# A change to a kernel

A Trainium2 kernel in raw Bass. Each change is traced through the code before it is run; then its result is given, and at the end why.

## The inputs

From the reference program:

~~~python
D_MODEL = 2048
BATCH = 1
SEQ = 256
DEPTH = 2
PLE_DIM = 256
RET_WIDTH = D_MODEL // 2
RET_HEADS = 4
RET_HEAD_DIM = RET_WIDTH // RET_HEADS
RET_CHUNK = 128
RET_ROT_BASE = 10000.0
ATT_HEAD_DIM = 64
ATT_WIDTH = D_MODEL - RET_WIDTH
ATT_HEADS = ATT_WIDTH // ATT_HEAD_DIM
ATT_KV_HEADS = ATT_HEADS // 8
KV_WIDTH = ATT_KV_HEADS * ATT_HEAD_DIM
WINDOW = 128
ROPE_THETA = 10000.0
MIX_WIDTH = RET_WIDTH + ATT_WIDTH
SPLIT_SIZES = [RET_WIDTH, RET_WIDTH, RET_WIDTH, RET_WIDTH, ATT_WIDTH, KV_WIDTH, KV_WIDTH]
IN_WIDTH = sum(SPLIT_SIZES)
SPLIT_POINTS = np.cumsum(SPLIT_SIZES)[:-1].tolist()
D_FF = 5632
CONV_WIDTH = 3
LN_EPS = 1e-5
GN_EPS = 1e-6
DEEPNORM_ALPHA = (2 * DEPTH) ** 0.25
DEEPNORM_BETA = (8 * DEPTH) ** -0.25
kernel_name = "hybrid_retention_swa_sink_deepnorm"
F32 = jnp.float32
~~~

The reference program's inputs, by name, type and shape:

~~~text
x: float32 [1, 256, 2048]
p: float32 [2, 1, 256, 256]
positions: int32 [1, 256]
w_in: float32 [2, 2048, 5376]
w_out: float32 [2, 2048, 2048]
ret_norm_g: float32 [2, 1024]
ret_norm_b: float32 [2, 1024]
attn_sinks: float32 [2, 16]
ln1_g: float32 [2, 2048]
ln1_b: float32 [2, 2048]
w_ffn_up: float32 [2, 2048, 11264]
ffn_conv_w: float32 [2, 3, 11264]
ffn_conv_b: float32 [2, 11264]
w_ffn_down: float32 [2, 5632, 2048]
ln2_g: float32 [2, 2048]
ln2_b: float32 [2, 2048]
w_ple_gate: float32 [2, 2048, 2048]
b_ple_gate: float32 [2, 2048]
w_ple_proj: float32 [2, 256, 2048]
~~~

## The kernel

This version passes the check below. Parts that the changes do not touch are left out, as marked.

~~~python
from contextlib import ExitStack, contextmanager
import numpy as np
import concourse.bass as bass
from concourse import mybir
F32 = mybir.dt.float32
F32R = mybir.dt.float32r
I32 = mybir.dt.int32
ALU = mybir.AluOpType
ACT = mybir.ActivationFunctionType
AX_X = mybir.AxisListType.X
P = 128
D_MODEL, SEQ, DEPTH, PLE_DIM = 2048, 256, 2, 256
D_FF = 5632
M = SEQ // P
KD = D_MODEL // P
RET_HEADS, RET_DIM = 4, 256
RET_WIDTH = RET_HEADS * RET_DIM
ATT_HEADS, ATT_KV, ATT_DIM = 16, 2, 64
ATT_WIDTH = ATT_HEADS * ATT_DIM
RQ, RK, RV, RG, AQ = (n * RET_WIDTH for n in range(5))
AK = AQ + ATT_WIDTH
# ... lines 22 to 24 left out
ALPHA = float((2 * DEPTH) ** 0.25)
LN_EPS, GN_EPS = 1e-5, 1e-6
MASKED = -3.0e38
PANEL = 2048
SLOTS = 4
BANK = 512
FF_GROUP = 4
FF_GROUPS = D_FF // P // FF_GROUP
KFF = D_FF // P
HALF_PANELS = 4
KV_AT, KV_PANELS = HALF_PANELS, 2
OUT_PANELS = KD
PLE_PANELS = PLE_DIM // P
UP_BODY = 8
GATE_GROUPS = D_MODEL // BANK
# ... lines 40 to 45 left out
OUT_AT = made(IN_HALVES - 1)
GATE_AT = OUT_AT + OUT_PANELS
PLE_AT = GATE_AT + GATE_PANELS
UP_AT = PLE_AT + PLE_PANELS
DOWN_AT = UP_AT + FF_GROUPS * UP_BODY
PANELS = DOWN_AT + KFF
# ... lines 52 to 55 left out
BANKS_MADE = 2 * 7
# ... lines 57 to 83 left out
def unit(s, stage):
    n, odd = divmod(s - UNIT_START - stage, 2)
    return n if not odd and 0 <= n < UNITS else None
def layered(l, per_layer, n):
    return l * per_layer + n
class Chain:
    def __init__(self, eng, sem):
        self.eng, self.sem, self.base, self.n = eng, sem, 0, 0
# ... lines 92 to 118 left out
def build(nc, a, out):
    with ExitStack() as ctx:
        def sb(name, shape, dt=F32):
            return ctx.enter_context(nc.sbuf_tensor(name, shape, dt))
        def sem(name):
            return ctx.enter_context(nc.semaphore(name))
        xt = sb("xt", [P, M, D_MODEL])
# ... lines 126 to 129 left out
        w_hi = sb("w_hi", [P, SLOTS, PANEL], F32R)
        w_lo_at = nc.sbuf_base
        w_lo = sb("w_lo", [P, SLOTS, PANEL], F32R)
        raw = nc.alloc_sbuf_tensor_at("raw", [P, SLOTS, PANEL], F32, offset=w_lo_at)
        vec = sb("vec", [P, 2, D_MODEL])
        scratch = sb("scratch", [P, 6656])
# ... lines 136 to 142 left out
        small = sb("small", [P, 128])
        ln_cols = sb("ln_cols", [P, 4, DEPTH, KD])
# ... lines 145 to 159 left out
        scoresT = [proj[:, 0, 512 * h:512 * h + 384] for h in range(RET_HEADS)]
        attT = proj[:, :, AQ:AK].rearrange("p m (c t) -> p c m t", t=P)
        gate_sums = work[:, 4096:8192].rearrange("p (m c) -> p m c", m=M)
        ret_y = scratch[:, 0:2048].rearrange("p (m c) -> p m c", m=M)
        ret_sig = proj[:, 1, 0:2 * RET_WIDTH].rearrange("p (m c) -> p m c", m=M)
        x1_sin, x2_sin = vec[:, 1, 0:512], vec[:, 1, 512:1024]
        decay = vec[:, 1, 1024:].rearrange("p (h b t) -> p h b t", h=RET_HEADS, b=2)
        ple_bias = scratch[:, 0:2048]
        z = scratch[:, 2048:3072].rearrange("p (u c t) -> p u c t", u=2, c=4)
        tmp = [scratch[:, 4096:5120], scratch[:, 5120:6144]]
        summed = scratch[:, 0:1024].rearrange("p (c t) -> p c t", t=SEQ)
        x_lo_part = scratch[:, 1024:2048].rearrange("p (c t) -> p c t", t=SEQ)
        conv_rows = scratch[:, 4096:4608].rearrange("p (k c) -> p k c", k=4)
        conv = scratch[:, 6144:6144 + 4 * 2 * KFF].rearrange("p (k c) -> p k c", k=4)
        ln_stats = small[:, 0:48].rearrange("p (m n s) -> p m n s", m=M, n=4)
        ln_moments = small[:, 96:100].rearrange("p (m s) -> p m s", m=M)
# ... lines 176 to 182 stand in the diff
        row_max = [small[:, 54 + 4 * u:58 + 4 * u] for u in range(2)]
        neg_max = [small[:, 62 + 4 * u:66 + 4 * u] for u in range(2)]
        sink_gap = [small[:, 70 + 4 * u:74 + 4 * u] for u in range(2)]
        row_sum = [small[:, 78 + 4 * u:82 + 4 * u] for u in range(2)]
        conv_group = small[:, 0:32].rearrange("p (k h c) -> p k h c", k=4, h=2)
        ps = ctx.enter_context(nc.psum_tensor("ps", [P, 8, BANK], F32))
        raw_arrived = [sem(f"raw_arrived{s}") for s in range(SLOTS)]
        hi_split = sem("hi_split")
        panels_split = sem("panels_split")
        panels_used = sem("panels_used")
        banks_made = sem("banks_made")
        x_loaded = [sem(f"x_loaded{m}") for m in range(M)]
        ident_loaded = sem("ident_loaded")
        consts_loaded = sem("consts_loaded")
        freq_loaded = sem("freq_loaded")
        p_loaded = sem("p_loaded")
# ... lines 199 to 202 left out
        conv_loaded = sem("conv_loaded")
# ... lines 204 to 225 left out
        probsT_done = sem("probsT_done")
        probsT_copied = sem("probsT_copied")
        att_done = sem("att_done")
        att_copied = sem("att_copied")
        att_hi = sem("att_hi")
        att_lo = sem("att_lo")
        ret_scores_done = sem("ret_scores_done")
        ret_scores_masked = sem("ret_scores_masked")
        ret_done = sem("ret_done")
        ret_copied = sem("ret_copied")
        ret_var = sem("ret_var")
        ret_std = sem("ret_std")
        ret_sigmoid = sem("ret_sigmoid")
        ret_gated = [sem(f"ret_gated{pair}") for pair in range(2)]
        ret_transposed = sem("ret_transposed")
        ret_hi = sem("ret_hi")
# ... lines 242 to 247 stand in the diff
        ln_normed = [sem(f"ln_normed{m}") for m in range(M)]
        x_applied = sem("x_applied")
        out_ready = sem("out_ready")
        gate_taken = sem("gate_taken")
        ple_made = sem("ple_made")
        ple_taken = sem("ple_taken")
        conv_transposed = sem("conv_transposed")
        conv_copied = sem("conv_copied")
        conv_begun = sem("conv_begun")
        conv_group_set = sem("conv_group_set")
        x_lo_copied = sem("x_lo_copied")
        gate_summed = sem("gate_summed")
        up_summed = sem("up_summed")
        gate_conv = sem("gate_conv")
        gate_sigmoid = sem("gate_sigmoid")
# ... lines 263 to 288 left out
        def _(sp):
            def load(l, at, i, step, src, shape):
                s = at % SLOTS
                k, w = shape
                sp.wait_ge(panels_used, layered(l, PANELS, at + 1) + i * step)
                stand_alone(sp)
                sp.dma_start(raw[:, s, :].rearrange("p (k w) -> p k w", k=k),
                             src.rearrange("(k p) w -> p k w", p=P)).then_inc(raw_arrived[s], 16)
            def in_half(l, q):
                for j in range(HALF_PANELS):
                    load(l, made(q) - HALF_PANELS + j, 0, 0,
                         a["w_in"][l, j * 512:(j + 1) * 512, HALVES[q]:HALVES[q] + 512], (4, 512))
                    if l == q == 0 and j == 0:
                        for m in range(M):
                            sp.dma_start(xt[:, m, :], a["x"][0, m * P:(m + 1) * P, :]).then_inc(x_loaded[m], 16)
            sp.dma_start(ident[:, :], a["c_ident"]).then_inc(ident_loaded, 16)
            for l in range(DEPTH):
# ... lines 306 to 313 left out
                for n in range(8, OUT_PANELS):
                    load(l, OUT_AT + n, 0, 0, a["w_out"][l, (n - 8) * P:(n - 7) * P, :], (1, D_MODEL))
                for n in range(GATE_PANELS):
                    row, col = (n % 4) * 512, (n // 4) * 512
                    load(l, GATE_AT + n, 0, 0, a["w_ple_gate"][l, row:row + 512, col:col + 512], (4, 512))
                for n in range(PLE_PANELS):
                    load(l, PLE_AT + n, 0, 0, a["w_ple_proj"][l, n * P:(n + 1) * P, :], (1, D_MODEL))
# ... lines 321 to 325 left out
                with sp.Fori(0, KFF // 4) as i:
                    for j in range(4):
                        load(l, DOWN_AT + j, i, 4, a["w_ffn_down"][l, bass.ds(i * 512 + j * P, P), :], (1, D_MODEL))
            for m in range(M):
                for half in range(2):
                    cols = slice(half * 1024, half * 1024 + 1024)
                    sp.wait_ge(out_ready, 2 * m + half + 1)
                    sp.dma_start(out[0, m * P:(m + 1) * P, cols], xt[:, m, cols]).then_inc(stored, 16)
            sp.wait_ge(stored, 16 * 2 * M)
        @block.gpsimd
        def _(pool):
# ... lines 337 to 342 left out
            for l in range(DEPTH):
# ... lines 344 to 358 left out
                if l == 0:
                    for n, name in enumerate(("ln1_g", "ln1_b", "ln2_g", "ln2_b")):
                        for row in range(DEPTH):
# ... lines 362 to 382 left out
        def _(act):
            link = Chain(act, act_step)
            def split(l, at, i=0, step=0):
                act.wait_ge(raw_arrived[at % SLOTS],
                            (layered(l, PANELS // SLOTS, at // SLOTS + 1) + i * (step // SLOTS)) * 16)
                nc.scalar.copy(w_hi[:, at % SLOTS, :], raw[:, at % SLOTS, :]).then_inc(hi_split, 1)
            def used(l, n):
                return layered(l, PANELS, n + SLOTS)
            def take_z(l, norm, m, q):
                n = T_ORDER.index((m, q))
                gains, offsets = columns(l, norm)
                act.wait_ge(transposed, nth(l, norm, m, q))
                act.wait_ge(cols_loaded, 16 * 4 * DEPTH)
                if n >= 2:
                    act.wait_ge(xT_lo_done, nth(l, norm, *T_ORDER[n - 2]))
                for c in range(4):
                    k = 4 * q + c
                    last = nc.scalar.activation(z[:, n % 2, c, :], transposed_part(m, q)[:, c, :], ACT.Identity,
                                                bias=offsets[:, k:k + 1], scale=gains[:, k:k + 1])
                link(last)
            def take_hi(l, norm, m, q, z_taken=False):
                if l == norm == 0:
                    act.wait_ge(transposed, nth(l, norm, m, q))
                    nc.scalar.copy(part_of_x(xT_hi, m, q), transposed_part(m, q)).then_inc(xT_hi_done, 1)
                    return
                if (m, q) in Z_ON_VECTOR:
                    act.wait_ge(z_made, nth_z(l, norm, m, q))
# ... lines 410 to 415 stand in the diff
            def normalise(l, norm, m, q):
                act.wait_ge(ln_ready, M * (2 * l + norm) + m + 1)
                part = xt[:, m, q * BANK:(q + 1) * BANK]
                nc.scalar.activation(part, part, ACT.Identity, bias=mean_off[:, m:m + 1],
# ... lines 420 to 425 stand in the diff
                take_hi(l, norm, 0, 0)
                take_z(l, norm, 0, 1)
                root(before, stage, 1)
                take_hi(l, norm, 0, 1, z_taken=True)
                normalise(before, stage, 1, 0)
                normalise(before, stage, 1, 1)
                normalise(before, stage, 0, 2)
                take_hi(l, norm, 1, 0)
                normalise(before, stage, 1, 2)
                take_hi(l, norm, 1, 1)
                split(l, at + 2)
                normalise(before, stage, 0, 3)
                take_hi(l, norm, 0, 2)
                normalise(before, stage, 1, 3)
                take_hi(l, norm, 1, 2)
                split(l, at + 3)
# ... lines 442 to 444 left out
            for l in range(DEPTH):
                def take_kv():
                    act.wait_ge(panels_used, used(l, KV_AT + KV_PANELS))
# ... lines 448 to 456 left out
                def take_half(q):
                    act.wait_ge(panels_used, used(l, made(q)))
# ... lines 459 to 465 left out
                def exponentials(n):
                    u, keys = n % 2, P * (1 + n // 4)
                    act.wait_ge(max_done, layered(l, UNITS, n + 1))
                    for h in range(4):
                        nc.scalar.activation(probs[u][:, h, 0:keys], probs[u][:, h, 0:keys], ACT.Exp,
                                             bias=neg_max[u][:, h:h + 1], accum_out=row_sum[u][:, h:h + 1])
# ... lines 472 to 500 left out
                def split_attention(j):
                    act.wait_ge(panels_used, used(l, OUT_AT - (j < 2)))
# ... lines 503 to 505 left out
                if l == 0:
                    split(l, 0)
# ... lines 508 to 511 left out
                    split(l, 1)
                    take_hi(l, 0, 0, 2)
                    take_hi(l, 0, 1, 2)
                    split(l, 2)
                    take_hi(l, 0, 0, 3)
                    take_hi(l, 0, 1, 3)
                    split(l, 3)
                else:
                    enter(l, 0, 0)
                for s in range(3, STEPS):
# ... lines 522 to 525 left out
                    split(l, s + 1)
# ... lines 527 to 558 left out
                for n in range(8, OUT_PANELS):
                    split(l, OUT_AT + n + 1)
                split(l, GATE_AT + 1)
                enter(l, 1, GATE_AT)
                def gate_sigmoid_of(m, half):
                    cols = slice(half * 1024, half * 1024 + 1024)
                    act.wait_ge(gate_taken, layered(l, M * GATE_GROUPS, 4 * half + 4))
                    nc.scalar.activation(gate_sums[:, m, cols], gate_sums[:, m, cols], ACT.Sigmoid).then_inc(ple_sigmoid, 1)
                for n in range(3, GATE_PANELS):
                    split(l, GATE_AT + n + 1)
# ... lines 569 to 574 left out
                split(l, PLE_AT + 1)
                split(l, UP_AT)
                gate_sigmoid_of(1, 1)
                gate_sigmoid_of(0, 1)
                for n in range(1, 5):
                    split(l, UP_AT + n)
                def begin_conv(half, p, i):
                    if p == 0:
                        act.wait_ge(panels_used, used(l, UP_AT + 4 * half + 4) + i * UP_BODY)
# ... lines 584 to 586 left out
                    elif p == 1:
# ... lines 588 to 590 left out
                        for c in range(FF_GROUP):
                            if half == 0:
                                dst = work[:, bass.ds(i * (FF_GROUP * SEQ) + c * SEQ, SEQ)]
                            else:
                                dst = tmp[1][:, c * SEQ:(c + 1) * SEQ]
                            last = nc.scalar.activation(
                                dst, summed[:, c, :], ACT.Identity,
                                bias=conv_group[:, 3, half, c:c + 1], scale=conv_group[:, 2, half, c:c + 1])
                            if c % 2:
                                last.then_inc(conv_begun, 1)
                    elif p == 3 and half == 0:
                        act.wait_ge(gate_conv, layered(l, FF_GROUPS, 1) + i)
                        stand_alone(act)
                        nc.scalar.activation(tmp[0], work[:, bass.ds(i * (FF_GROUP * SEQ), FF_GROUP * SEQ)],
                                             ACT.Sigmoid).then_inc(gate_sigmoid, 1)
                with act.Fori(0, FF_GROUPS - 1) as i:
                    for j in range(UP_BODY):
                        split(l, UP_AT + 4 + j + 1, i, UP_BODY)
                        begin_conv(j // 4, j % 4, i)
                def down_step(j, i):
                    split(l, DOWN_AT + j, i, 4)
                    act.wait_ge(panels_used, used(l, DOWN_AT + j - 3) + i * 4)
                    nc.scalar.copy(xT_hi[:, j % 4, :], work[:, bass.ds(i * (4 * SEQ) + j * SEQ, SEQ)]).then_inc(g_hi, 1)
                for j in range(4):
                    if j < 3:
                        split(l, DOWN_AT - 4 + j + 1)
                    else:
                        down_step(0, 0)
                    begin_conv(0, j, FF_GROUPS - 1)
                for j in range(4):
                    if j == 0:
                        begin_conv(1, 0, FF_GROUPS - 1)
                    down_step(j + 1, 0)
                    if j == 1:
                        begin_conv(1, 1, FF_GROUPS - 1)
                with act.Fori(1, KFF // 4 - 1) as i:
                    for j in range(4):
                        down_step(j + 1, i)
                for j in range(3):
                    down_step(j + 1, KFF // 4 - 1)
                nc.scalar.activation(unused, ident[:, 0:1], ACT.Sqrt)
                if l < DEPTH - 1:
                    split(l + 1, 0)
# ... lines 634 to 639 stand in the diff
            link = Chain(dve, dve_step)
            tt, ts, stt = nc.vector.tensor_tensor, nc.vector.tensor_scalar, nc.vector.scalar_tensor_tensor
            def used(l, n):
                return layered(l, PANELS, n + SLOTS)
            def split(l, at, i=0, step=0):
                dve.wait_ge(hi_split, layered(l, PANELS, at + 1) + i * step)
                tt(w_lo[:, at % SLOTS, :], raw[:, at % SLOTS, :],
                   w_hi[:, at % SLOTS, :].bitcast(F32), ALU.subtract).then_inc(panels_split, 1)
            def residual(l, stage, m, n, factor):
                b = 4 * m + n
                if b < 7:
                    dve.wait_ge(banks_made, layered(l, BANKS_MADE, 7 * stage + b + 1))
                else:
                    dve.wait_ge(panels_used, used(l, (GATE_AT, PANELS)[stage]))
# ... lines 654 to 667 stand in the diff
                dve.wait_ge(cols_loaded, 16 * 4 * DEPTH)
                if n >= 2:
                    dve.wait_ge(xT_lo_done, nth(l, norm, *T_ORDER[n - 2]))
                dve.wait_ge(transposed, nth(l, norm, m, q))
                for c in range(4):
                    k = 4 * q + c
                    last = ts(z[:, n % 2, c, :], transposed_part(m, q)[:, c, :], gains[:, k:k + 1], offsets[:, k:k + 1],
                              ALU.mult, ALU.add)
                last.then_inc(z_made, 1)
            def take_lo(l, norm, m, q):
                dve.wait_ge(xT_hi_done, nth(l, norm, m, q))
                whole = transposed_part(m, q) if l == norm == 0 else z[:, T_ORDER.index((m, q)) % 2, :, :]
                tt(part_of_x(xT_lo, m, q), whole, part_of_x(xT_hi, m, q).bitcast(F32),
                   ALU.subtract).then_inc(xT_lo_done, 1)
            def take(l, norm, m, q):
                if (m, q) in Z_ON_VECTOR:
                    take_z(l, norm, m, q)
                take_lo(l, norm, m, q)
# ... lines 686 to 693 stand in the diff
                statistics(before, stage, 1)
                dve.sem_inc(sums_taken, 1)
                take_lo(l, norm, 0, 1)
                take(l, norm, 1, 0)
                split(l, at + 1)
                take(l, norm, 1, 1)
                take(l, norm, 0, 2)
                split(l, at + 2)
                take(l, norm, 1, 2)
                take(l, norm, 0, 3)
                split(l, at + 3)
                take(l, norm, 1, 3)
            def apply(nth_norm, step):
                m, op, row = step // 2, (ALU.mult, ALU.add)[step % 2], 1 - step % 2
                dve.wait_ge(ln_vec_loaded, 32 * nth_norm)
                link(tt(xt[:, m, :], xt[:, m, :], vec[:, row, :], op))
# ... lines 710 to 714 left out
            def turns(dst, src, turn):
                link(ts(dst, src, 1.0 / turn, ROUND, ALU.mult, ALU.add))
                link(ts(dst, dst, ROUND, None, ALU.subtract))
            def less(k, part):
                link(stt(angle, k, -part, angle, ALU.mult, ALU.add))
            def reduce_angles(piece):
                if piece == 0:
                    dve.wait_ge(freq_loaded, 16 * (M + 1))
                    link(nc.vector.tensor_copy(position_f[:, :], position[:, :]))
                    for m in range(M):
                        last = ts(angle[:, m, :], freq, position_f[:, m:m + 1], None, ALU.mult)
                    link(last)
                    turns(coarse_k, angle, 2.0 * np.pi * PERIODS)
                    for part in COARSE[0:3]:
                        less(coarse_k, part)
                elif piece == 1:
                    link(stt(fine_k, coarse_k, -COARSE[3], angle, ALU.mult, ALU.add))
                    turns(fine_k, fine_k, 2.0 * np.pi)
                    for k, part in ((fine_k, FINE[0]), (coarse_k, COARSE[3]), (fine_k, FINE[1])):
                        less(k, part)
                else:
                    for k, part in ((coarse_k, COARSE[4]), (fine_k, FINE[2]), (coarse_k, COARSE[5]), (coarse_k, COARSE[6])):
                        less(k, part)
                    pi = float(np.nextafter(np.float32(np.pi), np.float32(0)))
                    link(ts(angle, angle, pi, -pi, ALU.min, ALU.max))
                    link(stt(fine_k, angle, -1.0, angle, ALU.mult, ALU.max))
                    ts(fine_k, fine_k, -1.0, float(np.pi / 2), ALU.mult, ALU.add).then_inc(angles_reduced, 2)
            for l in range(DEPTH):
                if l == 0:
                    split(l, 0)
# ... lines 745 to 748 left out
                    split(l, 1)
                    take_lo(l, 0, 0, 2)
                    take_lo(l, 0, 1, 2)
                    split(l, 2)
                    take_lo(l, 0, 0, 3)
                    take_lo(l, 0, 1, 3)
                    split(l, 3)
                else:
                    enter(l, 0, 0, 1.0)
                def maxima(n):
# ... lines 759 to 763 left out
                    for e in range(2):
                        scores = ps[:, 4 + e, :].rearrange("p (c k) -> p c k", c=2)[:, :, 0:keys]
                        last = stt(probs[u].rearrange("p (c e) k -> p e c k", e=2)[:, e, :, 0:keys], scores,
                                   ATT_DIM ** -0.5, mask, ALU.mult, ALU.add)
                    link(last)
                    sink = sinks[:, 4 * quad:4 * quad + 4]
                    link(nc.vector.reduce_max(row_max[u], probs[u][:, :, 0:keys], AX_X))
                    link(tt(row_max[u], row_max[u], sink, ALU.max))
                    ts(neg_max[u], row_max[u], -1.0, None, ALU.mult)
                    tt(sink_gap[u], sink, row_max[u], ALU.subtract).then_inc(max_done, 1)
                def normalise(n):
                    u, keys = n % 2, P * (1 + n // 4)
                    dve.wait_ge(exp_done, layered(l, UNITS, n + 1))
                    link(tt(row_sum[u], row_sum[u], sink_gap[u], ALU.add))
                    link(nc.vector.reciprocal(row_sum[u], row_sum[u]))
                    p = probs[u][:, :, 0:keys]
                    tt(p, p, row_sum[u].unsqueeze(2).to_broadcast([P, 4, keys]), ALU.mult).then_inc(probs_done, 1)
                def mask_scores(h):
                    dve.wait_ge(ret_scores_done, layered(l, RET_HEADS, h + 1))
                    dve.wait_ge(ret_vec_loaded, layered(l, 48, 48))
                    tt(scoresT[h][:, 0:256].rearrange("p (b t) -> p b t", b=2),
                       ps[:, 6 + h % 2, 0:256].rearrange("p (b t) -> p b t", b=2),
                       decay[:, h, 0:1, :].to_broadcast([P, 2, P]), ALU.mult)
                    tt(scoresT[h][:, 256:384], ps[:, 6 + h % 2, 256:384], decay[:, h, 1, :],
                       ALU.mult).then_inc(ret_scores_masked, 1)
                def rotation(first, n, half, table, groups):
# ... lines 790 to 795 left out
                    def multiply():
                        dve.wait_ge(proj_copied, copied(l, groups))
                        tt(a, x1, sin, ALU.mult)
                        link(tt(b, x2, sin, ALU.mult))
                        tt(x1, x1, cos, ALU.mult)
                        link(tt(x2, x2, cos, ALU.mult))
                    def add():
                        tt(x1, x1, b, ALU.subtract)
                        link(tt(x2, x2, a, ALU.add))
                    return multiply, add
                def rotate_keys():
                    multiply, add = rotation(AK, ATT_KV, ATT_DIM // 2, RET_DIM // 2, 2)
                    multiply()
                    add()
# ... lines 810 to 813 left out
                    link(last)
# ... lines 815 to 818 left out
                def ret_gain(dst, v):
                    dve.wait_ge(ret_vec_loaded, layered(l, 48, 48))
                    g = proj[:, :, RG:AQ]
                    link(tt(dst, g, v.unsqueeze(1).to_broadcast([P, M, RET_WIDTH]), ALU.mult))
                def ret_gate(pair):
                    cols = slice(512 * pair, 512 * pair + 512)
                    y = ret_y[:, :, cols]
                    link(tt(y, y, proj[:, :, RG:AQ][:, :, cols], ALU.mult))
                    tt(y, y, ret_sig[:, :, cols], ALU.add).then_inc(ret_gated[pair], 1)
                def ret_statistics(pair):
                    for h in (2 * pair, 2 * pair + 1):
                        dve.wait_ge(ret_copied, layered(l, RET_HEADS, h + 1))
                        for m in range(M):
                            link(nc.vector.bn_stats(ret_stats, ret_y[:, m, h * RET_DIM:(h + 1) * RET_DIM]))
                            stand_alone(dve)
                            link(nc.vector.bn_aggr(ret_moments[:, m, h, :], ret_stats))
                    heads = slice(2 * pair, 2 * pair + 2)
                    ts(ret_rstd[:, :, heads], ret_moments[:, :, heads, 1], GN_EPS, None, ALU.add).then_inc(ret_var, 1)
                def ret_normalise(pair):
                    dve.wait_ge(ret_std, layered(l, 2, pair + 1))
                    r = ret_rstd[:, :, 2 * pair:2 * pair + 2]
                    link(nc.vector.reciprocal(r, r))
                    for m in range(M):
                        for h in (2 * pair, 2 * pair + 1):
                            y = ret_y[:, m, h * RET_DIM:(h + 1) * RET_DIM]
                            last = ts(y, y, ret_moments[:, m, h, 0:1], ret_rstd[:, m, h:h + 1], ALU.subtract, ALU.mult)
                    link(last)
                def take_ret_transposed(pair):
                    for b in (2 * pair, 2 * pair + 1):
                        dve.wait_ge(ret_hi, layered(l, 4, b + 1))
                        tt(xT_lo[:, 2 * b:2 * b + 2, :], chunks(RET_PSUM[b]),
                           xT_hi[:, 2 * b:2 * b + 2, :].bitcast(F32), ALU.subtract).then_inc(ret_lo, 1)
                def split_attention(j):
                    dve.wait_ge(att_hi, layered(l, 4, j + 1))
                    part = xT_hi[:, 8 + 2 * j:10 + 2 * j, :].rearrange("p c (m t) -> p c m t", m=M)
                    tt(xT_lo[:, 8 + 2 * j:10 + 2 * j, :].rearrange("p c (m t) -> p c m t", m=M),
                       attT[:, 2 * j:2 * j + 2, :, :], part.bitcast(F32), ALU.subtract).then_inc(att_lo, 1)
                def take_p():
                    dve.wait_ge(pT_hi_done, l + 1)
                    tt(pT_lo[:, :, :].rearrange("p k t -> p (k t)"), ps[:, P_PSUM, :],
                       pT_hi[:, :, :].rearrange("p k t -> p (k t)").bitcast(F32), ALU.subtract).then_inc(pT_lo_done, 1)
                dve.wait_ge(consts_loaded, 16)
                dve.wait_ge(sinks_loaded, layered(l, 16, 16))
                for s in range(3, STEPS):
                    if s == RV_MADE + 4:
                        take_ret_transposed(1)
                    split(l, s + 1)
# ... lines 866 to 888 left out
                    if s == SILU + 1:
                        dve.wait_ge(ret_sigmoid, layered(l, 1, 1))
                        g = proj[:, :, RG:AQ]
                        link(tt(g, g, ret_sig, ALU.mult))
                    if s == SILU + 2:
                        ret_gain(ret_sig, vec[:, 0, RET_WIDTH:])
                    if s == SILU + 3:
                        ret_gain(proj[:, :, RG:AQ], vec[:, 0, 0:RET_WIDTH])
                    for pair in range(2):
                        if s == RET_PV[pair] + 1:
                            ret_statistics(pair)
                        if s == RET_PV[pair] + 2:
                            ret_normalise(pair)
                            ret_gate(pair)
                    if s in (RV_MADE - 1, RV_MADE):
                        for j in (2 * (s - RV_MADE + 1), 2 * (s - RV_MADE + 1) + 1):
# ... lines 905 to 911 stand in the diff
                    dve.wait_ge(panels_used, used(l, GATE_AT + 4 * g + 4))
                    dve.wait_ge(ple_vec_loaded, layered(l, 16, 16))
                    cols = slice(g * BANK, (g + 1) * BANK)
                    for m in range(M):
                        tt(gate_sums[:, m, cols], ps[:, GATE_BANKS[g] + m, :], ple_bias[:, cols],
                           ALU.add).then_inc(gate_taken, 1)
                for n in range(3, GATE_PANELS):
                    split(l, GATE_AT + n + 1)
                    if n % 4 == 0:
                        take_gate(n // 4 - 1)
                    if n in GATE_APPLY:
                        apply(2 * l + 1, GATE_APPLY.index(n))
                split(l, PLE_AT + 1)
                take_gate(GATE_GROUPS - 1)
                def set_taps(half, i):
                    link(nc.vector.tensor_copy(conv_group[:, :, half, :],
                                               conv[:, :, bass.ds(i * FF_GROUP + half * KFF, FF_GROUP)]))
                    dve.sem_inc(conv_group_set, 1)
                def convolve(half, p, i, taps=True):
                    group = work[:, bass.ds(i * (FF_GROUP * SEQ), FF_GROUP * SEQ)]
                    if p == 0:
                        for c in (0, 2):
                            dve.wait_ge(x_lo_copied, layered(l, 4 * FF_GROUPS, 2 * half + c // 2 + 1) + i * 4)
                            stand_alone(dve)
                            link(tt(summed[:, c:c + 2, :], ps[:, 4 - 4 * half + c:6 - 4 * half + c, 0:SEQ],
                                    x_lo_part[:, c:c + 2, :], ALU.add))
                        dve.sem_inc((gate_summed, up_summed)[half], 1)
                    elif p < 3:
                        dve.wait_ge(conv_begun, layered(l, 4 * FF_GROUPS, 2 * half + p) + i * 4)
                        for back in (1, 2):
                            for c in (2 * p - 2, 2 * p - 1):
                                if half == 0:
                                    dst = work[:, bass.ds(i * (FF_GROUP * SEQ) + c * SEQ + back, SEQ - back)]
                                else:
                                    dst = tmp[1][:, c * SEQ + back:(c + 1) * SEQ]
                                last = stt(dst, summed[:, c, 0:SEQ - back], conv_group[:, 2 - back, half, c:c + 1], dst,
                                           ALU.mult, ALU.add)
                            link(last)
                        if p == 2 and half == 0:
                            dve.sem_inc(gate_conv, 1)
                    else:
# ... lines 953 to 957 left out
                        link(tt(group, group, tmp[half], ALU.mult))
                dve.wait_ge(conv_copied, layered(l, 1, 1))
                set_taps(0, 0)
                def times_gate(m, half):
                    cols = slice(half * 1024, half * 1024 + 1024)
# ... lines 963 to 965 left out
                    else:
                        dve.wait_ge(panels_used, used(l, UP_AT))
                    gate = gate_sums[:, m, cols].rearrange("p (b c) -> p b c", b=2)
                    link(tt(gate, ps[:, 4 * m + 2 * half:4 * m + 2 * half + 2, :], gate, ALU.mult))
                    dve.sem_inc(ple_taken, 1)
                def finish_ple(m):
                    stt(xt[:, m, :], xt[:, m, :], ALPHA, gate_sums[:, m, :], ALU.mult, ALU.add)
                split(l, UP_AT)
                times_gate(1, 0)
                times_gate(1, 1)
                split(l, UP_AT + 1)
# ... lines 977 to 979 left out
                split(l, UP_AT + 2)
                finish_ple(0)
                split(l, UP_AT + 3)
                split(l, UP_AT + 4)
                stand_alone(dve)
                with link.loop(FF_GROUPS - 1, UP_LINKS) as i:
                    for j in range(UP_BODY):
                        split(l, UP_AT + 4 + j + 1, i, UP_BODY)
                        convolve(j // 4, j % 4, i)
                def down_step(j, i):
                    split(l, DOWN_AT + j, i, 4)
                    dve.wait_ge(g_hi, layered(l, KFF, j + 1) + i * 4)
                    tt(xT_lo[:, j % 4, :], work[:, bass.ds(i * (4 * SEQ) + j * SEQ, SEQ)],
                       xT_hi[:, j % 4, :].bitcast(F32), ALU.subtract).then_inc(g_split, 1)
                for j in range(4):
                    if j < 3:
                        split(l, DOWN_AT - 4 + j + 1)
                    else:
                        down_step(0, 0)
                    convolve(0, j, FF_GROUPS - 1)
                for j in range(4):
                    if j == 0:
                        convolve(1, 0, FF_GROUPS - 1)
                    down_step(j + 1, 0)
                    if j:
                        convolve(1, j, FF_GROUPS - 1, taps=False)
                stand_alone(dve)
                with dve.Fori(1, KFF // 4 - 1) as i:
                    for j in range(4):
# ... lines 1009 to 1016 stand in the diff
                link(stt(x, x, ln_moments[:, m, 0:1], vec[:, 1, half * 1024:half * 1024 + 1024], ALU.subtract, ALU.mult))
                stt(x, x, rstd[:, m:m + 1], vec[:, 0, half * 1024:half * 1024 + 1024], ALU.mult,
# ... lines 1019 to 1033 stand in the diff
        def _(pe):
            mm = nc.tensor.matmul
            def columns_by_tokens(l, at, i, first_bank, first_chunk, first, last):
                s = at % SLOTS
                def weights(k, c):
                    return slice(k * 512 + c * P, k * 512 + (c + 1) * P)
                def high(k):
                    x = xT[:, first_chunk + k, :, :].rearrange("p s t -> p (s t)")
                    for c in range(FF_GROUP):
                        done = mm(ps[:, first_bank + c, :], w_hi[:, s, weights(k, c)], x, start=first and k == 0,
                                  stop=last and k == 3)
                    return done
                def low(k):
                    for c in range(FF_GROUP):
                        done = mm(ps[:, first_bank + c, 0:SEQ], w_lo[:, s, weights(k, c)], xT_hi[:, first_chunk + k, :],
                                  start=False, stop=False, skip_group_check=True)
                    return done
                pe.wait_ge(hi_split, layered(l, PANELS, at + 1) + i * UP_BODY)
                for k in range(4 - last):
                    high(k)
                pe.wait_ge(panels_split, layered(l, PANELS, at + 1) + i * UP_BODY)
                for k in range(4):
                    done = low(k)
                if last:
                    done = high(3)
                done.then_inc(panels_used, 1)
            def panel(l, at, i, step, products, show=None, ends=True):
                pe.wait_ge(panels_split, layered(l, PANELS, at + 1) + i * step)
                for at_product, (bank, hi, lo, x_hi, x_lo, first, last, wait) in enumerate(products):
# ... lines 1063 to 1065 left out
                    for n, (x, w) in enumerate(pairs):
                        done = mm(bank, x, w, start=first and n == 0, stop=last and n == 2)
                    if show and last and not (ends and at_product == len(products) - 1):
                        done.then_inc(show, 1)
                if ends:
                    done.then_inc(panels_used, 1)
            def tokens_by_columns(s, k_chunks, width, x_slots, banks, first, last, xh=xT_hi, xl=xT_lo,
                                  order=None, waits={}):
                order = order or [(m, n) for m in range(M) for n in range((width + BANK - 1) // BANK)]
                found = []
                for k in range(k_chunks):
                    for m, n in order:
                        lo, hi = k * width + n * BANK, k * width + min(width, (n + 1) * BANK)
                        x = (slice(None), x_slots[k], slice(m * P, (m + 1) * P))
                        found.append((banks(m, n)[:, 0:hi - lo], w_hi[:, s, lo:hi], w_lo[:, s, lo:hi], xh[x], xl[x],
# ... lines 1081 to 1084 left out
            def transpose_x(l, norm, m, q):
# ... lines 1086 to 1089 left out
                for c in range(4):
                    k = 4 * q + c
                    last = transpose(ps[:, T_BANK[m, q], c * P:(c + 1) * P], xt[:, m, k * P:(k + 1) * P])
                last.then_inc(transposed, 1)
            def square(l, at, j, m, kind, first=False, last=False):
                s = (at + j) % SLOTS
                x, w = {"hi hi": (xT_hi, w_hi), "lo hi": (xT_lo, w_hi), "hi lo": (xT_hi, w_lo)}[kind]
                for c in range(4):
                    done = mm(ps[:, 2 + m, :], x[:, 4 * j + c, m * P:(m + 1) * P], w[:, s, c * 512:(c + 1) * 512],
                              start=first and c == 0, stop=last and c == 3)
                return done
            def enter(l, norm, at):
                def go(j, m):
                    pe.wait_ge(hi_split, layered(l, PANELS, at + j + 1))
                    pe.wait_ge(xT_hi_done, nth(l, norm, m, j))
                    if j == 0:
                        pe.wait_ge(panels_split, layered(l, PANELS, at + 1))
# ... lines 1107 to 1109 left out
                    done = square(l, at, j, m, "lo hi")
                    if j == 0 and m == 1:
                        done.then_inc(panels_used, 1)
                def low(j):
                    pe.wait_ge(panels_split, layered(l, PANELS, at + j + 1))
                    square(l, at, j, 0, "hi lo", last=j == 3)
                    square(l, at, j, 1, "hi lo", last=j == 3).then_inc(panels_used, 1)
# ... lines 1117 to 1146 left out
            def wide(l, at, slot, first, last, i=0, step=0, xh=xT_hi, xl=xT_lo, order=None, waits={}, show=None, ends=True):
                panel(l, at, i, step,
                      tokens_by_columns(at % SLOTS, 1, D_MODEL, [slot], lambda m, n: ps[:, 4 * m + n, :],
                                        first, last, xh, xl, order, waits), show, ends)
            pe.sem_inc(panels_used, SLOTS)
# ... lines 1152 to 1154 left out
            for l in range(DEPTH):
# ... lines 1156 to 1172 left out
                def scores(n):
# ... lines 1174 to 1177 left out
                    for c in range(2):
                        for e in range(2):
                            half = slice(64 * e, 64 * e + 64)
# ... lines 1181 to 1196 left out
                def attend(n):
                    quad, u, kc = n % 4, n % 2, 1 + n // 4
                    pe.wait_ge(probsT_copied, layered(l, 2 * UNITS, 2 * n + 2))
                    v = slice(AV + (quad // 2) * ATT_DIM, AV + (quad // 2 + 1) * ATT_DIM)
# ... lines 1201 to 1228 left out
                def ret_attend(h, v_groups):
                    pe.wait_ge(proj_copied, copied(l, v_groups))
                    pe.wait_ge(ret_scores_masked, layered(l, RET_HEADS, h + 1 if h < 2 else RET_HEADS))
                    s, cols = scoresT[h], slice(RV + h * RET_DIM, RV + (h + 1) * RET_DIM)
                    y = ps[:, 4 + h, :].rearrange("p (m c) -> p m c", m=M)
                    mm(y[:, 0, :], s[:, 0:P], proj[:, 0, cols], start=True, stop=True)
                    mm(y[:, 1, :], s[:, 2 * P:3 * P], proj[:, 0, cols], start=True, stop=False)
                    mm(y[:, 1, :], s[:, P:2 * P], proj[:, 1, cols], start=False, stop=True).then_inc(ret_done, 1)
# ... lines 1237 to 1246 left out
                for s in range(4, STEPS):
                    if s in (KV_AT, KV_AT + 1):
                        n = s - KV_AT
                        panel(l, s, 0, 0,
                              tokens_by_columns(s % SLOTS, 8, 256, range(8 * n, 8 * n + 8),
                                                lambda m, n: ps[:, m, :], n == 0, n == 1))
                    elif s < RV_MADE:
# ... lines 1254 to 1256 left out
                        panel(l, s, 0, 0,
                              tokens_by_columns(s % SLOTS, 4, 512, range(4 * j, 4 * j + 4),
                                                lambda m, n: ps[:, 2 - 2 * (group(q) % 2) + m, :], j == 0, j == 3))
                    else:
# ... lines 1261 to 1268 left out
                        panel(l, s, 0, 0,
                              tokens_by_columns(s % SLOTS, 2, 1024, (8 + 2 * j, 9 + 2 * j),
# ... lines 1271 to 1292 left out
                def last_pair(l, at, slots, between=None):
                    for m in range(M):
                        for n in range(4):
# ... lines 1296 to 1299 left out
                            wide(l, at + 1, slots[1], False, True, order=[(m, n)], show=banks_made, ends=ends)
                for n in range(8, OUT_PANELS - 2):
                    wide(l, OUT_AT + n, n - 8, False, False)
                last_pair(l, OUT_AT + OUT_PANELS - 2, (6, 7), between=lambda: transpose_x(l, 1, 0, 0))
                enter(l, 1, GATE_AT)
# ... lines 1305 to 1309 left out
                for g in range(1, GATE_GROUPS):
                    if g == GATE_GROUPS - 1:
                        pe.wait_ge(conv_copied, l + 1)
                    for j in range(4):
                        at = GATE_AT + 4 * g + j
                        panel(l, at, 0, 0,
                              tokens_by_columns(at % SLOTS, 4, 512, range(4 * j, 4 * j + 4),
# ... lines 1317 to 1347 left out
                last_pair(l, DOWN_AT + KFF - 2, (2, 3),
                          between=(lambda: transpose_x(l + 1, 0, 0, 0)) if l < DEPTH - 1 else None)
                if l < DEPTH - 1:
# ... lines 1351 to 1360 left out
    after = (i[None, :] - i[:, None])[None, None] + P * np.arange(2)[None, :, None, None]
# ... lines 1362 to 1368 left out
def kernel(**inputs):
# ... lines 1370 to 1377 left out
    out = nc.dram_tensor("out_x", (1, SEQ, D_MODEL), F32, kind="ExternalOutput").ap()
# ... lines 1379 to 1381 left out
~~~

## The check

Each version is built for the chip and then run in the instruction-level simulator with its race detector on. The run must end, and the outputs must be finite and agree with the reference within bounds. A version can fail by a data race, a semaphore race, a deadlock, NaN or inf, wrong values, a read of memory that it has not written, or a refusal by the build. The simulator fills memory that was never written with NaN and refuses most reads of bytes that still belong to an earlier tile.

## Change 1, to the kernel above

~~~diff
--- before.py
+++ after.py
@@ -176,7 +176,13 @@
         rstd = small[:, 100:102]
         mean_off = small[:, 102:104]
         eps = small[:, 104:105]
+        squares = small[:, 106:114].rearrange("p (m n) -> p m n", m=M)
+        sums = small[:, 114:122].rearrange("p (m n) -> p m n", m=M)
+        shift = small[:, 122:124]
+        square_sum = small[:, 124:126]
+        offset = small[:, 126:128]
         unused = small[:, 105:106]
+        unwanted = tmp[0][:, 0:BANK]
         ret_moments = small[:, 0:16].rearrange("p (m h s) -> p m h s", m=M, h=RET_HEADS)
         ret_stats = small[:, 16:22]
         ret_rstd = small[:, 24:32].rearrange("p (m h) -> p m h", m=M)
@@ -242,6 +248,9 @@
         ret_lo = sem("ret_lo")
         sums_taken = sem("sums_taken")
         bank_stats = sem("bank_stats")
+        bank_summed = sem("bank_summed")
+        shift_made = sem("shift_made")
+        bank_squared = sem("bank_squared")
         ln_var = sem("ln_var")
         ln_std = sem("ln_std")
         ln_ready = sem("ln_ready")
@@ -410,6 +419,13 @@
                 elif not z_taken:
                     take_z(l, norm, m, q)
                 nc.scalar.copy(part_of_x(xT_hi, m, q), z[:, T_ORDER.index((m, q)) % 2, :, :]).then_inc(xT_hi_done, 1)
+            def square_banks(l, stage, m):
+                done = 4 * (2 * l + stage + (m and l == DEPTH - 1 and stage))
+                act.wait_ge(shift_made, done // 4 + 1)
+                for n in range(4):
+                    act.wait_ge(bank_summed, done + n + 1)
+                    nc.scalar.activation(unwanted, xt[:, m, n * BANK:(n + 1) * BANK], ACT.Square, bias=shift[:, m:m + 1],
+                                         accum_out=squares[:, m, n:n + 1]).then_inc(bank_squared, 1)
             def root(l, norm, m):
                 act.wait_ge(ln_var, M * (2 * l + norm) + m + 1)
                 nc.scalar.activation(rstd[:, m:m + 1], ln_moments[:, m, 1:2], ACT.Sqrt, bias=eps).then_inc(ln_std, 1)
@@ -420,6 +436,7 @@
                                      scale=rstd[:, m:m + 1]).then_inc(ln_normed[m], 1)
             def enter(l, norm, at):
                 before, stage = (l, 0) if norm else (l - 1, 1)
+                square_banks(before, stage, 0)
                 root(before, stage, 0)
                 normalise(before, stage, 0, 0)
                 normalise(before, stage, 0, 1)
@@ -634,6 +651,7 @@
                     split(l + 1, 1)
                 else:
                     for m in range(M):
+                        square_banks(l, 1, m)
                         root(l, 1, m)
         @block.vector
         def _(dve):
@@ -654,14 +672,48 @@
                 part = xt[:, m, n * BANK:(n + 1) * BANK]
                 link(stt(part, part, factor, ps[:, b, :], ALU.mult, ALU.add))
                 nc.vector.bn_stats(ln_stats[:, m, n, :], part).then_inc(bank_stats, 1)
-            def statistics(l, stage, m):
-                dve.wait_ge(bank_stats, layered(l, 16, 8 * stage + 4 * m + 4))
-                nc.vector.bn_aggr(ln_moments[:, m, :],
-                                  ln_stats[:, m, :, :].rearrange("p n s -> p (n s)")).then_inc(ln_var, 1)
+            def sums_before(l, stage, m):
+                return 4 * ((2 * l + stage) + (m and l == DEPTH - 1 and stage))
+            def residual_sum(l, stage, m, n, factor):
+                b = 4 * m + n
+                if b < 7:
+                    dve.wait_ge(banks_made, layered(l, BANKS_MADE, 7 * stage + b + 1))
+                else:
+                    dve.wait_ge(panels_used, used(l, (GATE_AT, PANELS)[stage]))
+                part = xt[:, m, n * BANK:(n + 1) * BANK]
+                stt(part, part, factor, ps[:, b, :], ALU.mult, ALU.add, accum_out=sums[:, m, n:n + 1]).then_inc(bank_summed, 1)
+                if n == 0:
+                    dve.wait_ge(bank_summed, sums_before(l, stage, m) + 1)
+                    ts(shift[:, m:m + 1], sums[:, m, 0:1], -1.0 / BANK, None, ALU.mult).then_inc(shift_made, 1)
+            def finish_statistics(l, stage, m):
                 dve.wait_ge(ln_std, M * (2 * l + stage) + m + 1)
                 link(nc.vector.reciprocal(rstd[:, m:m + 1], rstd[:, m:m + 1]))
                 stt(mean_off[:, m:m + 1], ln_moments[:, m, 0:1], -1.0, rstd[:, m:m + 1], ALU.mult,
                     ALU.mult).then_inc(ln_ready, 1)
+            def statistics(l, stage, m):
+                dve.wait_ge(bank_stats, 4 * (2 * l + stage) + 4)
+                nc.vector.bn_aggr(ln_moments[:, m, :],
+                                  ln_stats[:, m, :, :].rearrange("p n s -> p (n s)")).then_inc(ln_var, 1)
+                finish_statistics(l, stage, m)
+            def mean_of_sums(l, stage, m):
+                dve.wait_ge(bank_summed, sums_before(l, stage, m) + 4)
+                link(nc.vector.reduce_sum(ln_moments[:, m, 0:1], sums[:, m, :], AX_X))
+                link(ts(ln_moments[:, m, 0:1], ln_moments[:, m, 0:1], 1.0 / D_MODEL, None, ALU.mult))
+                link(tt(offset[:, m:m + 1], ln_moments[:, m, 0:1], shift[:, m:m + 1], ALU.add))
+                link(tt(offset[:, m:m + 1], offset[:, m:m + 1], offset[:, m:m + 1], ALU.mult))
+            def variance_of_sums(l, stage, m):
+                dve.wait_ge(bank_squared, sums_before(l, stage, m) + 4)
+                link(nc.vector.reduce_sum(square_sum[:, m:m + 1], squares[:, m, :], AX_X))
+                stt(ln_moments[:, m, 1:2], square_sum[:, m:m + 1], 1.0 / D_MODEL, offset[:, m:m + 1], ALU.mult,
+                    ALU.subtract).then_inc(ln_var, 1)
+                finish_statistics(l, stage, m)
+            def split_part(l, at, part):
+                dve.wait_ge(hi_split, layered(l, PANELS, at + 1))
+                cols = slice(part * 1024, part * 1024 + 1024)
+                done = tt(w_lo[:, at % SLOTS, cols], raw[:, at % SLOTS, cols], w_hi[:, at % SLOTS, cols].bitcast(F32),
+                          ALU.subtract)
+                if part:
+                    done.then_inc(panels_split, 1)
             def take_z(l, norm, m, q):
                 n = T_ORDER.index((m, q))
                 gains, offsets = columns(l, norm)
@@ -686,8 +738,11 @@
             def enter(l, norm, at, factor):
                 before, stage = (l, 0) if norm else (l - 1, 1)
                 for n in range(4):
-                    residual(before, stage, 0, n, factor)
-                statistics(before, stage, 0)
+                    residual_sum(before, stage, 0, n, factor)
+                    if n < 2:
+                        split_part(l, at, n)
+                mean_of_sums(before, stage, 0)
+                variance_of_sums(before, stage, 0)
                 for n in range(4):
                     residual(before, stage, 1, n, factor)
                 take_lo(l, norm, 0, 0)
@@ -905,7 +960,7 @@
                             split_attention(j)
                     if s == RV_MADE + 2:
                         take_ret_transposed(0)
-                for n in range(8, OUT_PANELS):
+                for n in range(8, OUT_PANELS - 1):
                     split(l, OUT_AT + n + 1)
                 enter(l, 1, GATE_AT, ALPHA)
                 def take_gate(g):
@@ -1009,8 +1064,6 @@
                         down_step(j + 1, i)
                 for j in range(3):
                     down_step(j + 1, KFF // 4 - 1)
-                if l < DEPTH - 1:
-                    split(l + 1, 0)
             def finish(m, half):
                 x = xt[:, m, half * 1024:half * 1024 + 1024]
                 dve.wait_ge(ln_vec_loaded, 32 * 2 * DEPTH)
@@ -1019,15 +1072,17 @@
                     ALU.add).then_inc(out_ready, 1)
             l = DEPTH - 1
             for n in range(4):
-                residual(l, 1, 0, n, 1.0)
-            statistics(l, 1, 0)
+                residual_sum(l, 1, 0, n, 1.0)
+            mean_of_sums(l, 1, 0)
+            residual_sum(l, 1, 1, 0, 1.0)
+            variance_of_sums(l, 1, 0)
+            residual_sum(l, 1, 1, 1, 1.0)
             finish(0, 0)
-            residual(l, 1, 1, 0, 1.0)
-            residual(l, 1, 1, 1, 1.0)
+            residual_sum(l, 1, 1, 2, 1.0)
+            residual_sum(l, 1, 1, 3, 1.0)
+            mean_of_sums(l, 1, 1)
             finish(0, 1)
-            residual(l, 1, 1, 2, 1.0)
-            residual(l, 1, 1, 3, 1.0)
-            statistics(l, 1, 1)
+            variance_of_sums(l, 1, 1)
             finish(1, 0)
             finish(1, 1)
         @block.tensor
~~~

### Trace

1. Hunks, in diff order.
- Views `squares` 106:114, `sums` 114:122, `shift` 122:124, `square_sum` 124:126 and `offset` 126:128 of `small`; `unwanted` = `tmp[0][:, 0:BANK]` = scratch 4096:4608.
- Semaphores `bank_summed`, `shift_made`, `bank_squared`.
- ScalarE: `square_banks` is new, called in `enter` before `root` for m=0, and in the tail for both m.
- VectorE: `residual_sum`, `mean_of_sums`, `variance_of_sums`, `finish_statistics` and `split_part` are new; `statistics` has a new `bank_stats` threshold.
- VectorE `enter`: row tile 0 takes the sums path, and the split of panel `at` moves inside in two halves.
- The OUT loop ends one trip earlier, and `split(l + 1, 0)` goes.
- The tail uses sums for both m, in a new order.

2. `small` columns. The printed names end at 105 (`unused`). The new ones run from 106 to 127 without overlap, inside `[P, 128]`. No SBUF is added.

3. Semaphore `bank_stats`. Only `residual` increments it, now called only for m=1 in `enter`: (l=0, stage 0), (0, 1), (1, 0), four each. The values after them are 4, 8 and 12. `4 * (2 * l + stage) + 4` gives 4, 8 and 12. The printed code has no other waiter.

4. Semaphore `bank_summed`. The three enters raise it to 4, 8, 12; the tail m=0 gives 16 and m=1 gives 20. `sums_before` gives 0, 4, 8 for the enters. In the tail m=0 gives 4·3=12, and m=1 gives 4·(3+1)=16, since `(m and l == DEPTH - 1 and stage)` is 1 there. For l=1, stage 0 the term is 0. ScalarE's `done` has the same values. `shift_made` waits are 1, 2, 3, 4, 5, and each n==0 call adds one, five in all. `bank_squared` climbs 4 to 20 and its waits are 4, 8, 12, 16, 20. `ln_var` still gets one increment per (norm, m), in m order.

5. Could the two queues block each other in `enter`? VectorE runs `residual_sum(n=0)`, raises `bank_summed` to +1, waits for it, makes `shift`, and does the first half split. That half waits `hi_split` for `at`. ScalarE issues `split(l, OUT_AT + n + 1)` with n=15, which is GATE_AT (OUT_AT+16), before its `enter`; at the layer boundary `split(l + 1, 0)` also comes first. That split needs the slot of panel OUT_AT+12, which PE releases in the `range(8, OUT_PANELS - 2)` loop, before `last_pair`. ScalarE then squares banks 0 to 3 as VectorE sums them. VectorE waits `bank_squared` in `variance_of_sums`, then raises `ln_var`; ScalarE's `root` raises `ln_std`; `finish_statistics` follows. No cycle appears.

6. Is each panel split once? The VectorE OUT loop now stops at n=14, so its last is OUT_AT+15. `split_part(l, at, 0)` and `(…, 1)` cover columns 0:1024 and 1024:2048 of GATE_AT, and only part 1 increments `panels_split`. For l=1, panel 0 is handled likewise in place of the removed call. Layer 0 panel 0 retains its explicit `split(l, 0)`. PE's first use waits for `panels_split` at `at + 1`, so it sees part 1; part 0 is earlier on the same queue. The Trainium skill (PSUM page) states that VectorE's queue is strict FIFO, so part 0 finishes no later. PE's remaining m=0 work needs panels up to OUT_AT+15, already split, so it can produce the banks.

7. Same-engine read after write. The skill's VectorE page warns that a value used by the next instruction may be stale without a wait. `shift` reads `sums[:, m, 0:1]` behind `wait_ge(bank_summed, sums_before + 1)`. `mean_of_sums` waits for +4, which the n=3 sum raises; that sum follows the `shift` instruction in FIFO order, so `shift` has landed before `tt(offset, …)`. The steps inside are linked. `square_sum` is linked before the `stt`. `ln_moments[:, m, 1:2]` reaches ScalarE through `ln_var`, and `reciprocal` is linked before `rstd` is used.

8. Lost `link` after the residual. Before, `bn_stats` read the part next; now ScalarE reads it after `bank_summed`. ScalarE's `normalise` overwrites xt only after `ln_ready`, behind `bank_squared`. In the tail `finish(0, 0)` overwrites xt[0] after `variance_of_sums(l, 1, 0)`, so the squares have been read. `finish(1, …)` also follows its own variance. `sums` columns for m=1 are separate from those of m=0.

9. Operands. `residual_sum` takes one PSUM input and one SBUF input, which VectorE allows; `accum_out` goes to an fp32 `[P, 1]` column. ScalarE's Square uses a per-partition bias and an accumulator output, both features of ACTIVATE. Every new name is written before its first read: `squares` by ScalarE, `shift` and `sums` by VectorE.

10. Arithmetic. `shift` = −mean of bank 0; `squares` sum (x+shift)²; dividing the total by 2048 and subtracting (mean+shift)² is the variance. The offset is small, so cancellation is mild and well inside fp32.

11. `unwanted`, the riskiest write. It covers scratch 4096:4608, the same columns as `conv_rows`. Is a DMA into `conv_rows`, or a PE read of them, live during `enter`? The Pool load and its wait stand in left-out lines, as do PE's conv transposes. The printed `pe.wait_ge(conv_copied, l + 1)` only fixes that they finish before the last gate group. The printed lines therefore do not decide this. Against `tmp[0]` itself, the convolve ends before the last down panels, which precede `bank_summed` at the boundary. The four squares write `unwanted` in turn with nothing reading it, on one FIFO queue, without a wait between them; whether the check wants one is left open.

12. PSUM reuse. `sums_taken` still follows all eight residuals. The waits of `transpose_x` are left out; the printed chain to `ln_normed` remains intact.

13. Weighing. Counts, order and arithmetic all close. The riskiest access is the `unwanted` write over `conv_rows`, whose ordering is not printed, and no printed line shows the two overlapping. For the shared statistics, `dve.wait_ge(bank_squared, sums_before(l, stage, m) + 4)` closes the handoff. The forecast is a pass, with a data race on scratch 4096:4608 as the main alternative.

Verdict before the run: it passes the check (chance of passing: 62 in 100).

### Result

The version failed with a data race.

~~~text
RaceCondition: Single-core race (core 0)
WRITE(scratch) without proper synchronization with prior op WRITE(scratch) that updates conv_loaded to 16, but this WRITE only waited on conv_loaded >= 0. The prior op is SDMA packets on SWDGE queue 0 (qPoolDynamic) engines 0,1,2,3,4,5,6,7,8,9,10,11,12,13,14 (#19 on engine 0).
Prior Instruction I-825 :  PL DMACopy out=[dt.float32@scratch_set+4096:[[6656, 88], [1, 128]]] in=[dt.float32@in_ffn_conv_w_set:[[128, 88], [1, 128]]] queue=qPoolDynamic mode=Copy oob_is_err=True cce_op=AluOpType.bypass single_packet=False ant_dge_precooked=False  update:S[conv_loaded]+=16
Current Instruction I-1188 : ACT Activation wait:S[bank_summed]>=1 out=[dt.float32@scratch_set+4096:[[6656, 128], [1, 512]], dt.float32@small_set+106:[[128, 128], [1, 1]]] in=[dt.float32@xt_set:[[4096, 128], [1, 512]], dt.float32@small_set+122:[[128, 128], [1, 1]], 1, 0] func=ActivationFunctionType.Square  update:S[bank_squared]++1
~~~

## Trying a fix

Step 11 found it: ACT I-1188 writes `unwanted` at 4096, unordered after Pool DMA I-825, which fills `conv_rows` and updates `conv_loaded` to 16. Waiting for it would still destroy unread rows. The squares need another destination: PSUM bank `4 * m + n`, whose sum was taken before `bank_summed`.

~~~diff
--- before.py
+++ after.py
@@ -183,5 +183,4 @@
         offset = small[:, 126:128]
         unused = small[:, 105:106]
-        unwanted = tmp[0][:, 0:BANK]
         ret_moments = small[:, 0:16].rearrange("p (m h s) -> p m h s", m=M, h=RET_HEADS)
         ret_stats = small[:, 16:22]
@@ -425,5 +424,5 @@
                 for n in range(4):
                     act.wait_ge(bank_summed, done + n + 1)
-                    nc.scalar.activation(unwanted, xt[:, m, n * BANK:(n + 1) * BANK], ACT.Square, bias=shift[:, m:m + 1],
+                    nc.scalar.activation(ps[:, 4 * m + n, :], xt[:, m, n * BANK:(n + 1) * BANK], ACT.Square, bias=shift[:, m:m + 1],
                                          accum_out=squares[:, m, n:n + 1]).then_inc(bank_squared, 1)
             def root(l, norm, m):
~~~

ScalarE no longer writes `scratch` for the squares. Each 512-column fp32 output fills one bank after `residual_sum` has read it. In `enter`, PE's row 1 products use banks 4 to 7; the first transpose of normalised row 0 must follow `ln_normed`, hence the squares. In the tail no matmul writes a bank after its sum is taken. Unprinted PE waits and a second race hidden by the first are the remaining risks; a pass is likely. Chance of passing: 80 in 100.

The patched version passed the check.

The run confirms that moving the squares' discarded output out of `scratch` ends the reported race; the patched version was not run on a chip. The patch cures the fault. DMA I-825 fills only part of `conv_rows`: columns 4096:4224 of `scratch` on 88 partitions, the first of its four rows. "Waiting for it would still destroy unread rows" and the forecast's `ln_normed` order for PE rest on left-out lines, so both are guesses. `tmp[1]` is another place, if no left-out line uses it then.

## Why change 1 failed

A DMA's write and a write to the same bytes by an engine that did not issue it need a wait between them; the message shows it for this pair. Before the change the statistics used `bn_stats`, which wrote only to `small`, so `enter` made no such write.

The result on a chip could be wrong. The Trainium skill's DMA page says a transfer's data is known to have landed only at the full semaphore count; no printed wait holds the Square for that count or for the transposes.

The trace in hindsight. Step 11 found the place, naming `unwanted` over `conv_rows` as "the same columns", then closed with "The printed lines therefore do not decide this". They do go far: the printed `conv_copied` wait before PE's last gate group lets the taps be consumed after `enter(l, 1, GATE_AT)`, so the rows may be live through the first squares. `square_banks` prints only waits on `shift_made` and `bank_summed`, and no printed producer of those ties back to `conv_loaded`. That `conv_copied` wait is only an upper bound, as step 11 read it; betting on an unseen order was the error. Step 13's "Counts, order and arithmetic all close" is false for the order, which step 11 had left open. Its "no printed line shows the two overlapping" took a missing line for an order in time.

Step 11 also let four Squares write one buffer without a wait, "on one FIFO queue". The patched version gives each of the four its own bank, so its run does not test that. Whether the single buffer would have failed by itself is not run. The FIFO argument in steps 6 and 7 is a different one: there the consumer waits on the completion semaphore of a later instruction of the same queue, and the patched version keeps those lines and passes.

To carry over. When a change picks a discard output inside a shared scratch buffer, list every view of those columns, DMA destinations included, and require an order after the last write and the last read of each live one.
